# A change to a kernel

A Trainium2 kernel in raw Bass. Each change is traced through the code before it is run; then its result is given, and at the end why.

## The inputs

From the reference program:

~~~python
D_MODEL = 2048
BATCH = 1
SEQ = 512
DEPTH = 2
DEC_BATCH = 1
DEC_SEQ = 64
PAST_LEN = 256
CHUNK = 64
D_MIX = D_MODEL
HEAD_DIM = 128
D_LRU = D_MIX // 2
LRU_BLOCKS = 8
LRU_BLOCK = D_LRU // LRU_BLOCKS
CONV_W = 4
LRU_C = 8.0
D_BAND = D_MIX // 4
N_BAND_HEADS = D_BAND // HEAD_DIM
BAND_PAST_CHUNKS = 8
BAND_PAST = BAND_PAST_CHUNKS * CHUNK
REL_CLIP = 256
D_DSA = D_MIX - D_LRU - D_BAND
N_DSA_HEADS = D_DSA // HEAD_DIM
N_IDX_HEADS = 16
IDX_DIM = 64
TOPK_MAX = 256
Q_BLOCK = 128
ROPE_THETA = 500000.0
ROPE_FRAC = 4
EPS = 1e-6
NEG = -1e30
SPLITS = (D_LRU, D_LRU, D_BAND, D_BAND, D_BAND, D_BAND, D_DSA, D_DSA, D_DSA, D_DSA,
          N_IDX_HEADS * IDX_DIM, IDX_DIM, N_IDX_HEADS)
D_IN = sum(SPLITS)
kernel_name = 'hybrid_streaming_encoder_step'
_drawn_inputs = setup_inputs
def setup_inputs(seed: int = 0) -> dict:
    key = jax.random.key(seed)
    ks = jax.random.split(key, 32)
    f32 = jnp.float32
    def nrm(k, shape, s):
        return jax.random.normal(k, shape, f32) * s
    band_rows = min(BAND_PAST, PAST_LEN)
    return {
        'x_prompt': nrm(ks[0], (BATCH, SEQ, D_MODEL), 1.0),
        'x_sample': nrm(ks[1], (DEC_BATCH, DEC_SEQ, D_MODEL), 1.0),
        'c_prompt': nrm(ks[2], (BATCH, D_MODEL), 1.0),
        'c_sample': nrm(ks[3], (DEC_BATCH, D_MODEL), 1.0),
        'state_conv': nrm(ks[4], (DEPTH, DEC_BATCH, CONV_W - 1, D_LRU), 1.0),
        'state_lru': nrm(ks[5], (DEPTH, DEC_BATCH, D_LRU), 0.5),
        'cache_band_k': nrm(ks[6], (DEPTH, DEC_BATCH, band_rows, N_BAND_HEADS, HEAD_DIM), 1.0),
        'cache_band_v': nrm(ks[7], (DEPTH, DEC_BATCH, band_rows, N_BAND_HEADS, HEAD_DIM), 1.0),
        'cache_dsa_k': nrm(ks[8], (DEPTH, DEC_BATCH, PAST_LEN, N_DSA_HEADS, HEAD_DIM), 1.0),
        'cache_dsa_v': nrm(ks[9], (DEPTH, DEC_BATCH, PAST_LEN, N_DSA_HEADS, HEAD_DIM), 1.0),
        'cache_dsa_idx_k': nrm(ks[10], (DEPTH, DEC_BATCH, PAST_LEN, IDX_DIM), 1.0),
        'g_norm': 1.0 + nrm(ks[11], (DEPTH, D_MODEL), 0.02),
        'w_ada': nrm(ks[12], (DEPTH, D_MODEL, 3 * D_MODEL), 0.5 * D_MODEL ** -0.5),
        'b_ada': nrm(ks[13], (DEPTH, 3 * D_MODEL), 0.02),
        'w_in': nrm(ks[14], (DEPTH, D_MODEL, D_IN), D_MODEL ** -0.5),
        'conv_w': nrm(ks[15], (DEPTH, CONV_W, D_LRU), CONV_W ** -0.5),
        'conv_b': nrm(ks[16], (DEPTH, D_LRU), 0.02),
        'w_rg': nrm(ks[17], (DEPTH, LRU_BLOCKS, LRU_BLOCK, LRU_BLOCK), LRU_BLOCK ** -0.5),
        'b_rg': nrm(ks[18], (DEPTH, D_LRU), 0.02),
        'w_ig': nrm(ks[19], (DEPTH, LRU_BLOCKS, LRU_BLOCK, LRU_BLOCK), LRU_BLOCK ** -0.5),
        'b_ig': nrm(ks[20], (DEPTH, D_LRU), 0.02),
        'lru_lambda': jax.random.uniform(ks[21], (DEPTH, D_LRU), f32, 4.3, 9.0),
        'rel_bias': nrm(ks[22], (DEPTH, N_BAND_HEADS, 2 * REL_CLIP + 1), 0.5),
        'g_branch': 1.0 + nrm(ks[23], (DEPTH, D_MIX), 0.02),
        'w_out': nrm(ks[24], (DEPTH, D_MIX, D_MODEL), D_MIX ** -0.5),
        'g_final': 1.0 + nrm(ks[25], (D_MODEL,), 0.02),
    }
def setup_inputs(seed=0):
    import zlib
    import numpy as np
    out = dict(_drawn_inputs(seed))
    spreads = {}
    factors = {'b_rg': 8.0, 'b_ig': 7.882, 'g_branch': 6.601, 'g_final': 2.725}
    for name, (base, spread) in spreads.items():
        noise = np.random.default_rng([zlib.crc32(name.encode()), seed]).standard_normal(out[name].shape)
        drawn = base * np.exp(spread * noise) if base else spread * noise
        out[name] = __import__('jax').numpy.asarray(drawn.astype(out[name].dtype))
    for name, factor in factors.items():
        out[name] = (out[name] * factor).astype(out[name].dtype)
    return out
~~~

## The kernel

This version passes the check below. Parts that the changes do not touch are left out, as marked.

~~~python
from contextlib import ExitStack
import concourse.bass as bass
import numpy as np
from concourse import mybir
F32 = mybir.dt.float32
F32R = mybir.dt.float32r
BF16 = mybir.dt.bfloat16
ALU = mybir.AluOpType
ACT = mybir.ActivationFunctionType
AX = mybir.AxisListType
P = 128
D_MODEL, SEQ, DEC, PAST, DEPTH = 2048, 512, 64, 256, 2
KT = D_MODEL // P
T = SEQ + DEC
HALF = T // 2
# ... lines 16 to 18 left out
CHUNK, CONV_W, EPS, NEG, TAKEN = 64, 4, 1e-6, -1e30, -3e38
# ... lines 20 to 24 left out
QI = 1
LRU = QI + 8
HEAD = LRU + 2 * G
OUT = HEAD + 8 * 4
# ... lines 29 to 49 left out
NS = PAST + DEC
# ... lines 51 to 53 left out
ACC = {1: 0, 2: 256, 3: 640, 4: 1152}
SEL = {0: 0, 1: 128, 2: 384, 3: 768, 4: 1280}
NK = {0: 128, 1: 256, 2: 384, 3: 512, 4: NS}
# ... lines 57 to 61 left out
def build(nc, inp, out, scratch):
    with ExitStack() as ctx:
# ... lines 64 to 84 left out
        acc = sb("acc", [P, 1472])
# ... lines 86 to 88 left out
        top8 = sb("top8", [P, 3, 8])
# ... lines 90 to 94 left out
        ident = sb("ident", [P, P])
# ... lines 96 to 99 left out
        vec2_of = [sb(f"vec2_{n}", [P, 48]) for n in range(DEPTH)]
# ... lines 101 to 135 left out
        vrow_of = [v[:, 0:2 * P].rearrange("p (a n) -> p a n", a=2) for v in (acc, qi_raw)]
# ... lines 137 to 156 left out
        misc = ctx.enter_context(nc.psum_tensor("misc", [P, 4, 512], F32))
        s_ps = [misc[:, 0, :], misc[:, 1, :]]
        t_ps = misc[:, 2, :]
        o_ps = misc[:, 3, :]
# ... lines 161 to 165 left out
        xt_read = sem("xt_read")
# ... lines 167 to 174 left out
        sel_ready = sem("sel_ready")
# ... lines 176 to 201 left out
        evac = sem("evac")
# ... lines 203 to 213 left out
        t_read = sem("t_read", 1)
# ... lines 215 to 238 left out
        rel_out = sem("rel_out")
# ... lines 240 to 246 left out
        def hold(eng, s, value):
            eng.wait_ge(s, value + start[s.name])
            if not isinstance(value, int):
                eng.sem_inc(ticks, 1)
# ... lines 251 to 265 left out
        def key_cols(b):
            return slice(0, NK[b]) if b < 4 else slice(SEQ, KEYS)
        PARTS = ((0, SEQ, 0), (SEQ, T, 1))
        T_EV = 3 + 8 * 8 + 4
# ... lines 270 to 275 left out
        def _(sp):
            for s, n in started:
                sp.sem_inc(s, n)
            for dst, src in (
                (ident[:, :], inp["ident"]),
                (c_row[0:KT], inp["c_prompt"].rearrange("a (r p) -> (a r) p", p=P)),
                (c_row[KT:2 * KT], inp["c_sample"].rearrange("a (r p) -> (a r) p", p=P)),
            ):
                sp.dma_start(dst, src).then_inc(c_in, 16)
            sp.dma_start(ones[:, :], inp["ones"]).then_inc(ones_in, 16)
            for i in range(10):
                b, slot, cols = i % 5, i % 5, slice(i // 5 * XC, (i // 5 + 1) * XC)
                if i >= 5:
                    sp.wait_ge(xt_read, 2 * (i - 4))
                src = inp["x_prompt"][0, b * P:(b + 1) * P, cols] if b < 4 else inp["x_sample"][0][:, cols]
                sp.dma_start(x_row[slot][0:src.shape[0], :], src).then_inc(x_in[slot], 16)
            for dst, src in (
                (swap_i[:, :], inp["swap_i"]), (swap_d[:, :], inp["swap_d"]),
                (lbf[0:8, 0:384], inp["rel_bias"].rearrange("l h n -> (l h) n")[:, REL - P + 1:]),
            ):
                sp.dma_start(dst, src).then_inc(const_in, 16)
            def load_front(l, n):
# ... lines 298 to 300 left out
                sp.dma_start(raw[:, n % RING, :, 0:w], inp["w_in"][l].rearrange("(k p) n -> p k n", p=P)
                             [:, c * KC:(c + 1) * KC, col:col + w]).then_inc(raw_in[n % RING], 16)
            w_ada = inp["w_ada"][0].rearrange("(k p) n -> p k n", p=P)
            for j in range(HALF_ROWS):
                col = (j // 2 + j % 2 * (KT // KC)) * AB
                for s in range(4):
                    if j > 0:
# ... lines 308 to 316 stand in the diff
                w = inp["w_ada"][layer].rearrange("(k p) n -> p k n", p=P)
                n = LATE_AT[l] + i
                if i == 0:
# ... lines 320 to 325 left out
            for l in range(DEPTH):
                w_in = inp["w_in"][l].rearrange("(k p) n -> p k n", p=P)
                w_out = inp["w_out"][l].rearrange("(k p) n -> p k n", p=P)
                def load(w, t, col, width=P, cs=range(4)):
                    for c in cs:
                        hold(sp, lo_ready, chunk_no(l, t, c) + 1 - RING)
                        sp.dma_start(raw[:, c, :, 0:width],
                                     w[:, c * KC:(c + 1) * KC, bass.ds(col, width)]).then_inc(raw_in[c], 16)
# ... lines 334 to 338 left out
                sp.dma_start(rope[:, :, :], inp["rope_i"]).then_inc(rope_in, 16)
                sp.dma_start(ci[:, :, :], inp["cache_dsa_idx_k"][l, 0].rearrange("(b p) n -> p b n", p=P))\
# ... lines 341 to 348 left out
                for g in range(G):
                    load(w_in, LRU + 2 * g, COL_XA + g * P, cs=(0, 1))
                    if 5 + 2 * g < LATE[l]:
                        load_late(l, 5 + 2 * g)
                    load(w_in, LRU + 2 * g, COL_XA + g * P, cs=(2, 3))
                    load(w_in, LRU + 1 + 2 * g, COL_ZA + g * P, cs=(0, 1))
                    if 6 + 2 * g < LATE[l]:
                        load_late(l, 6 + 2 * g)
                    load(w_in, LRU + 1 + 2 * g, COL_ZA + g * P, cs=(2, 3))
                    hold(sp, gates_made, l * G + g)
                    sp.dma_start(w_rg[:, :], inp["w_rg"][l, g]).then_inc(gate_w_in, 16)
                    sp.dma_start(w_ig[:, :], inp["w_ig"][l, g]).then_inc(gate_w_in, 16)
                def load_head_extras(h, values):
# ... lines 362 to 364 left out
                    else:
                        hold(sp, y_neg, (l * 8 + h) * 5)
                        if h < HEADS:
                            sp.dma_start(bias, scratch["windows"][l * HEADS + h]).then_inc(bias_in, 16)
                    src = inp[f"cache_{kind}_{'v' if values else 'k'}"][l, 0, :, h % HEADS, :]
                    sp.dma_start(cv if values else ck, src.rearrange("(b p) n -> p b n", p=P))\
                        .then_inc(cv_in if values else ck_in, 16)
                for h in range(8):
# ... lines 373 to 378 left out
                    if h == HEADS - 1:
                        sp.dma_start(rope[0:32, :, :], inp["rope_d"]).then_inc(rope_in, 16)
# ... lines 381 to 392 left out
                load(w_out, OUT, 0)
                load_head_extras(7, True)
                load(w_out, OUT + 1, P)
                load(w_out, OUT + 2, 2 * P, cs=(0, 1, 2))
                hold(sp, norm_x, (l + 1) * 2 * KT)
                for s in range(4):
                    sp.dma_start(x_old[s], scratch["x_keep"][l, :, s]).then_inc(old_in[s], 16)
                load(w_out, OUT + 2, 2 * P, cs=(3,))
                load(w_out, OUT + 3, 3 * P)
                with sp.Fori(1, 4) as jj:
                    for s in range(4):
                        hold(sp, x_new, l * KT + 4 * jj + (s - 3))
                        sp.dma_start(x_old[s], scratch["x_keep"][l, :, 4 * jj + s]).then_inc(old_in[s], 16)
                        load(w_out, OUT + s + 4 * jj, jj * 512 + s * P)
            hold(sp, o_made, DEPTH * 40)
            sp.dma_start(g_row, bass.AP(inp["g_final"].tensor, 0, [[0, P], [1, D_MODEL]])).then_inc(g_in, 16)
# ... lines 409 to 422 left out
        def _(pool):
# ... lines 424 to 440 left out
            for l in range(DEPTH):
# ... lines 442 to 446 left out
                with pool.Fori(FRONT, OUT + 1) as t:
                    split(l, t)
                lower(l, KT, 0, G + HEADS)
                split(l, OUT + 1, cs=(0, 1, 2))
                lower(l, KT, G + HEADS, KT)
                split(l, OUT + 1, cs=(3,))
                with pool.Fori(OUT + 2, TILES) as t:
                    split(l, t)
        @block.tensor
        def _(pe):
            pe.wait_ge(c_in, 48)
            pe.wait_ge(psum_clear, 1)
            pe.transpose(proj[0][:, 0, 0:32], c_row, ident[0:32, 0:32]).then_inc(vec_made, 1)
            def turn_x(e):
# ... lines 461 to 464 left out
                if e >= 4:
                    pe.wait_ge(xt_read, e - 3)
                for k in range(4):
                    c = (e % 2 * 4 + k) * P
                    m = pe.transpose(misc[:, e % 4, k * P:k * P + n], x_row[slot][0:n, c:c + P],
                                     ident[0:n, 0:n])
                m.then_inc(xt_made, 1)
            def add_up(k):
                pe.wait_ge(x_squared, k + 1)
                for half in range(2):
                    m = pe.matmul(proj[0][:, half, 0:HALF], ones[:, :],
                                  squares[k % 4][:, half * HALF:(half + 1) * HALF],
                                  start=(k == 0), stop=(k == KT - 1))
                m.then_inc(square_used if k < KT - 1 else ss_made, 1)
            for e in range(12):
                turn_x(e)
            pe.wait_ge(ones_in, 16)
            pe.wait_ge(c_ready, 1)
# ... lines 483 to 490 stand in the diff
                                  start=True, stop=True)
                m.then_inc(ss_made, 1)
            def modulate(j, s):
                if s == 0 and j > 0:
                    hold(pe, ada_read, j)
                hold(pe, ada_in[s], (j + 1) * 16)
                for kk in range(KC):
                    m = pe.matmul(o_ps[32 * kk:32 * kk + 2, :], sc[:, s * KC + kk, :],
                                  ada_w[:, s, kk, :], start=(s == 0), stop=(s == 3),
                                  tile_position=(0, 32 * kk), skip_group_check=True)
                m.then_inc(ada_used, 1)
            def turn_modulation(j):
                hold(pe, ada_read, j + 1)
                if j > 1:
                    hold(pe, ada_added, j // 2)
                for i in range(AB // P):
                    m = pe.matmul(t_ps[:, 256 + j * 8 + 2 * i:258 + j * 8 + 2 * i],
# ... lines 508 to 526 stand in the diff
                        if c == 0:
                            pe.wait_ge(bank_free[b], l * USES[b] + use + 1)
                        if acts is not None:
                            pe.wait_ge(h_low_g, (l * 2 * KT + acts + (c + 1) * KC) // 2)
                            pe.wait_ge(h_low_v, (l * 2 * KT + acts + (c + 1) * KC) // 2)
                        pe.wait_ge(lo_ready, chunk_no(l, t, c) + 1 + RING)
                        for kk in range(KC):
                            k = c * KC + kk
                            for half in range(2):
                                cols = slice(half * HALF, (half + 1) * HALF)
                                dst = proj[b][0:width, half, 0:HALF]
                                pe.matmul(dst, w_hi[:, c, kk, 0:width], act_hi[:, k, cols],
                                          start=(k == 0), stop=False)
                                pe.matmul(dst, w_hi[:, c, kk, 0:width], act_lo[:, k, cols],
                                          start=False, stop=False)
                            for half in range(2):
                                cols = slice(half * HALF, (half + 1) * HALF)
                                m = pe.matmul(proj[b][0:width, half, 0:HALF], w_lo[:, c, kk, 0:width],
                                              act_hi[:, k, cols], start=False, stop=(k == KT - 1))
                        m.then_inc(chunks_used, 1)
                def quarter(n, kk):
                    c, t = n // FRONT, n % FRONT
                    k, at, w = c * KC + kk, n % RING, front_width(n)
                    if t == 0:
                        pe.wait_ge(h_low_g, l * KT + k // 2 + 1)
                        if k > 0:
                            pe.wait_ge(h_low_v, l * KT + (k + 1) // 2)
                    if n < 2:
                        pe.wait_ge(bank_free[1 - n], l * USES[1 - n] + 1)
                    if n == 2 and l > 0:
                        hold(pe, r_ready, l * 5)
                    if kk == 0:
                        pe.wait_ge(lo_ready, l * CHUNKS + n + 1 + RING)
                    for half in range(2):
                        cols = slice(half * HALF, (half + 1) * HALF)
                        dst = front[t][0:w, half, 0:HALF]
                        pe.matmul(dst, w_hi[:, at, kk, 0:w], act_hi[:, k, cols], start=(k == 0), stop=False)
                        pe.matmul(dst, w_hi[:, at, kk, 0:w], act_lo[:, k, cols], start=False, stop=False)
                    for half in range(2):
                        cols = slice(half * HALF, (half + 1) * HALF)
                        m = pe.matmul(front[t][0:w, half, 0:HALF], w_lo[:, at, kk, 0:w], act_hi[:, k, cols],
                                      start=False, stop=(k == KT - 1))
                    if kk == KC - 1:
                        m.then_inc(chunks_used, 1)
                def late_unit(i, u, b):
                    n = LATE_AT[l] + i
                    hold(pe, late_in[u], 16 * (n + 1))
                    for r in range(2):
                        for half in range(2):
                            for kk in range(KC):
                                k = r * KC + kk
                                m = pe.matmul(proj[b][32 * kk:32 * kk + 2, half, A_ROW:A_ROW + P],
                                              sc[:, u * 8 + k, :], late_w[:, u, k, half * P:(half + 1) * P],
                                              start=False, stop=(u == 1 and r == 1),
                                              tile_position=(0, 32 * kk), skip_group_check=True)
# ... lines 582 to 596 left out
                def swap(t_evac, b, perm, src, n, keys=False):
                    hold(pe, evac, l * OUT + t_evac + 1)
                    parts = ((0, 0, 0, HALF), (1, 0, HALF, T)) if not keys else \
                        ((0, 0, 0, HALF), (1, 0, HALF, SEQ), (1, SEQ - HALF, NEW_K, KEYS))
                    for half, at_, a, z in parts:
# ... lines 602 to 604 left out
                def t_event(e):
                    hold(pe, t_read, l * T_EV + e)
                def score(q, b, first=False):
                    hold(pe, roped, l * 17 + q + 2)
                    for hh in range(2):
                        e = 2 * (b - 1) + hh
                        hold(pe, idx_read, l * 64 + (8 * q + e - 3 if not first or e > 3 else 0))
                        rows = slice(64 * hh, 64 * hh + 64)
                        pe.matmul(idx_ps[e % 4][0:NQ[b], 0:NK[b]], qi_rot[rows, q_cols(b)],
                                  ki_t[rows, key_cols(b)], start=True, stop=True).then_inc(idx_made, 1)
                if l > 0:
                    hold(pe, x_whole, l)
                    hold(pe, bank_free[0], l * USES[0])
                    sum_squares(proj[0], sqx)
# ... lines 619 to 635 stand in the diff
                swap(KI, 1, swap_i[0:64, 0:64], ki_raw, 64)
                hold(pe, ci_in, (l + 1) * 16)
                hold(pe, ada_added, 4)
                t_event(0)
                for b in range(2):
                    m = pe.transpose(t_ps[0:64, b * P:(b + 1) * P], ci[:, b, :], ident[:, :])
                m.then_inc(t_made, 1)
                for kk in range(KC):
                    quarter(11, kk)
# ... lines 645 to 647 left out
                for b in range(5):
                    m = pe.transpose(t_ps[0:NQ[b], b * 80:b * 80 + 80], ki_raw[0:80, q_cols(b)],
                                     ident[0:80, 0:80])
# ... lines 651 to 653 left out
                hold(pe, t_read, l * T_EV + 2)
                hold(pe, evac, l * OUT + QI + 2)
# ... lines 656 to 682 left out
                def gates(g):
# ... lines 684 to 686 left out
                    for n, w in enumerate((w_rg, w_ig)):
# ... lines 688 to 692 left out
                def recurrent_block(g, first=False):
                    if first:
                        chunks(LRU, 1, 4, (0,))
                        score(6, 3)
                        chunks(LRU, 1, 4, (1,))
# ... lines 698 to 701 left out
                        chunks(LRU, 1, 4, (2,))
                        score(7, 1)
                        chunks(LRU, 1, 4, (3,))
                        score(7, 2)
                        chunks(LRU + 1, 0, 5, (0,))
                        score(7, 3)
                        chunks(LRU + 1, 0, 5, (1,))
                        score(7, 4)
                        late(7, 0)
                        chunks(LRU + 1, 0, 5, (2, 3))
# ... lines 712 to 802 left out
                for h in range(9):
                    for s in range(8):
# ... lines 805 to 822 left out
                        elif s == 6:
                            hold(pe, stat_ready, l + 1)
                            pe.transpose(t_ps[0:64, 0:P], stat[:, :, :].rearrange("p a g -> p (a g)"),
                                         ident[:, :]).then_inc(t_made, 1)
# ... lines 827 to 865 left out
        def _(act):
            for l in range(DEPTH):
                for n, (name, row, rows) in enumerate((
# ... lines 869 to 873 left out
                )):
                    src = inp[name][l]
# ... lines 876 to 878 left out
                    act.dma_start(vrow_of[l][row:row + rows, int(n > 6), :], src).then_inc(vec_in, 16)
# ... lines 880 to 894 left out
            for k in range(KT):
                if k % 8 == 0:
                    act.wait_ge(xt_read, 10 * (k // 8 + 1))
                hold(act, square_used, k - 3 if k > 3 else 0)
                act.activation(squares[k % 4], xy[:, k, :], ACT.Square).then_inc(x_squared, 1)
            def keep_first(c):
                act.dma_start(scratch["x_keep"][0][:, c * KC:(c + 1) * KC], xy[:, c * KC:(c + 1) * KC, :])\
# ... lines 902 to 904 left out
            act.dma_start(scratch["rows"], lbf[0:8, 0:640]).then_inc(rel_out, 16)
            for l in range(DEPTH):
# ... lines 907 to 926 left out
                def take(t, b, pairs, free):
                    for dst, src in pairs:
                        act.activation(dst, src, ACT.Copy)
                    act.drain().then_inc(evac, 1)
                    if free:
                        act.drain().then_inc(bank_free[b], 1)
                def t_take(e, pairs):
                    hold(act, t_made, l * T_EV + e + 1)
                    for dst, src in pairs:
                        act.activation(dst, src, ACT.Copy)
                    act.drain().then_inc(t_read, 1)
                for c in range(5):
# ... lines 939 to 941 left out
                        keep_first(c)
                    for n in FRONT_CHUNKS[c]:
                        upper_front(n)
# ... lines 945 to 958 stand in the diff
                upper(QI + 2, (0,))
                t_take(0, [(ki_t[64 * n:64 * n + 64, SEQ:NEW_K], t_ps[0:64, 0:2 * P]) for n in range(2)])
                upper(QI + 2, (1,))
# ... lines 962 to 971 left out
                t_take(1, [(kw_tok[:, 0:4, :], t_ps[:, 0:320].rearrange("p (b n) -> p b n", b=4)),
                           (kw_tok[0:DEC, 4, :], t_ps[0:DEC, 320:400])])
                act.dma_start(out["p_dsa_idx_k"][l, 0].rearrange("(b p) n -> p b n", p=P),
# ... lines 975 to 981 stand in the diff
                    take(QI + q, b, [(halves(qi_raw[:, :]), wide(proj[b]))], False)
                def relus(q, b, first=False):
                    for hh in range(2):
# ... lines 985 to 987 left out
                        act.activation(relu[e % 4][0:NQ[b], 0:NK[b]], idx_ps[e % 4][0:NQ[b], 0:NK[b]],
# ... lines 989 to 1017 left out
                def take_input(g):
                    tile_made(act, l, LRU + 2 * g)
                    hold(act, conv_ready, l * G + g)
                    hold(act, pad_ready, l + 1)
                    take(LRU, 1, [(lb[0][:, 3:3 + HALF], proj[1][:, 0, 0:HALF]),
                                  (lb[0][:, 3 + HALF:3 + SEQ], proj[1][:, 1, 0:SEQ - HALF]),
                                  (lb[0][:, S0 + 3:S0 + 3 + DEC], proj[1][:, 1, SEQ - HALF:HALF])], True)
                def take_gate_path(t, b, n):
# ... lines 1026 to 1028 left out
                    act.drain().then_inc(evac, 1)
                def gates(g):
                    hold(act, gates_made, l * G + g + 1)
                    hold(act, sq_used, l * SQ_U + g)
                    for n in range(2):
                        act.activation(lb[2 + n][:, 0:W].rearrange("p (a n) -> p a n", a=2),
                                       misc[:, 2 * n:2 * n + 2, 0:WH], ACT.Tanh, scale=0.5,
                                       bias=hb[:, n, bass.ds(g, 1)])
                    act.drain().then_inc(gates_read, 1)
                    act.activation(lb[4][:, 0:W], lb[2][:, 0:W], ACT.Tanh,
                                   scale=sp_[:, 4, bass.ds(g, 1)], bias=sp_[:, 4, bass.ds(g, 1)])
                    act.activation(lb[5][:, 0:W], lb[2][:, 0:W], ACT.Exp,
                                   scale=sp_[:, 5, bass.ds(g, 1)], bias=sp_[:, 5, bass.ds(g, 1)])
# ... lines 1042 to 1050 left out
                def recurrent_block(g, first=False):
                    if first:
                        upper(LRU + 1, (0,))
                        relus(6, 3)
                        upper(LRU + 1, (1,))
                        relus(6, 4)
                        upper(LRU + 1, (2,))
                        relus(7, 1)
                        upper(LRU + 1, (3,))
                        take_input(0)
                        relus(7, 2)
                        upper(LRU + 2, (0,))
                        relus(7, 3)
# ... lines 1064 to 1069 stand in the diff
                        upper(LRU + 1 + 2 * g, (2, 3))
                        take_input(g)
                        upper(LRU + 2 + 2 * g, (0, 1))
                        square_states(g - 1)
                        upper(LRU + 2 + 2 * g, (2, 3))
                    take_gate_path(LRU + 1 + 2 * g, 0, g)
# ... lines 1076 to 1078 left out
                def head_side(h, s):
                    q, k = q_t[h % 2], k_t[h % 2]
                    kind = "band" if h < HEADS else "dsa"
                    def exp(b):
                        hold(act, y_neg, l * 40 + 5 * h + b + 1)
                        x = s_sb[b % 2][0:NQ[b], 0:NK[b]]
# ... lines 1085 to 1087 left out
                    def take_turned(b, e):
                        hold(act, o_made, l * 40 + 5 * h + max(b - 1, 0))
                        if b < 4:
                            t_take(t_no(h, e), [(p_t[b % 2][:, 0:NK[b]], t_ps[:, 0:NK[b]])])
                        else:
                            t_take(t_no(h, e), [
                                (p_t[0][:, 0:2 * P].rearrange("p (b n) -> p b n", b=2)[:, :, 0:DEC],
                                 t_ps[:, 0:2 * P].rearrange("p (b n) -> p b n", b=2)[:, :, 0:DEC]),
                                (p_t[0][0:DEC, 2 * P:2 * P + DEC], t_ps[0:DEC, 2 * P:2 * P + DEC])])
                    def give(name, dst, tile):
                        act.dma_start(dst, tile).then_inc(tok_out, 16)
                    if s == 0:
                        hold(act, tok_out, l * TOK + 64 * h)
                        t_take(t_no(h, 0), [(k_tok[:, 0:4, :], t_ps.rearrange("p (b n) -> p b n", b=4))])
# ... lines 1102 to 1105 left out
                    elif s == 1:
                        t_take(t_no(h, 1), [(v_tok[:, 0:4, :], t_ps.rearrange("p (b n) -> p b n", b=4))])
# ... lines 1108 to 1115 left out
                    elif s == 4:
                        t_take(t_no(h, 4), [(k_tok[0:DEC, 4, :], t_ps[0:DEC, 0:P]),
                                        (v_tok[0:DEC, 4, :], t_ps[0:DEC, P:2 * P]),
                                        (k[:, SEQ:NEW_K], t_ps[:, 2 * P:4 * P])])
# ... lines 1120 to 1126 left out
                    elif s == 7:
# ... lines 1128 to 1130 left out
                        act.activation(sq[:, 0:SEQ], o_ps[:, 0:SEQ], ACT.Square).then_inc(o_read_a, 1)
                        if h == 7:
                            act.drain().then_inc(sq_made, 1)
                    elif s == 8:
                        hold(act, o_read_v, l * 16 + 2 * h + 2)
                        act.activation(sq[:, SEQ:T], o_ps[:, 0:DEC], ACT.Square)
                        act.drain().then_inc(o_read_a, 1)
                        act.drain().then_inc(sq_made, 1)
                def take_head(h, part):
# ... lines 1140 to 1145 left out
                    if part == 2 and h > 0:
                        hold(act, t_made, l * T_EV + t_no(h - 1, 4) + 1)
# ... lines 1148 to 1160 left out
                for h in range(9):
                    for s in range(8):
# ... lines 1163 to 1177 left out
                        elif s == 6:
                            hold(act, stat_out, l * 64)
                            t_take(2, [(stat_r[:, :], t_ps[0:64, 0:P])])
                            for n, name in enumerate(("p_conv", "p_lru", "s_conv", "s_lru")):
                                rows = slice((0, 24, 32, 56)[n], (24, 32, 56, 64)[n])
# ... lines 1183 to 1185 left out
                                act.dma_start(dst, stat_r[rows, :]).then_inc(stat_out, 16)
# ... lines 1187 to 1191 left out
                        if h == 8 and 2 <= s < 5:
                            upper(OUT + 1, (s - 2,))
# ... lines 1194 to 1201 left out
                upper(OUT + 1, (3,), more=3)
                def out_tile(j, last=False, first=False):
                    if not last and not first:
                        upper(OUT + 1 + j, range(4))
                    square(l * SQ_U + KT + 1 + j, xy[:, j, :] if isinstance(j, int)
                           else xy[:, bass.ds(j, 1), :].rearrange("p a n -> p (a n)"),
                           x_new, l * KT + j + 1)
                    act.dma_start(scratch["x_keep"][l + 1, :, j], xy[:, j, :] if isinstance(j, int)
                                  else xy[:, bass.ds(j, 1), :].rearrange("p a n -> p (a n)"))\
# ... lines 1211 to 1220 left out
        def _(dve):
# ... lines 1222 to 1228 left out
            dve.memset(selm[0:CHUNK, CHUNK:P], NEG)
# ... lines 1230 to 1241 left out
            for e in range(20):
                b, k4 = e // 2 % 5, e // 10 * 2 + e % 2
                n = P if b < 4 else DEC
                dve.wait_ge(xt_made, e + 1)
                dve.tensor_copy(xy[:, 4 * k4:4 * k4 + 4, b * P:b * P + n],
                                misc[:, e % 4, :].rearrange("p (k n) -> p k n", k=4)[:, :, 0:n])\
                    .then_inc(xt_read, 1)
            dve.drain()
            dve.memset(o_ps, 0.0)
            dve.tensor_tensor(sel[:, :], ident[:, 0:2], ident[:, 32:34], ALU.add)
            for a in (64, 96):
                dve.drain()
                dve.tensor_tensor(sel[:, :], sel[:, :], ident[:, a:a + 2], ALU.add)
            dve.drain().then_inc(sel_ready, 1)
            dve.wait_ge(const_in, CONSTS * 16)
# ... lines 1257 to 1271 left out
            def read_rows(j):
                hold(dve, ada_used, 4 * j + 4)
                if j > 1:
                    hold(dve, ada_turned, j - 1)
                dve.tensor_copy(ada_row[j % 2], o_ps).then_inc(ada_read, 1)
            def vectors(l):
                vec1, vec2, sp_ = vec1_of[l], vec2_of[l], sp_of[l]
# ... lines 1279 to 1300 left out
                dve.drain()
                tt(p_, p_, m_, ALU.add)
                dve.drain()
# ... lines 1304 to 1313 stand in the diff
                for a in range(2):
                    tt(mod[:, j0:j1, a], src[:, :, a], vec1[:, j0:j1], ALU.add)
            def scale_up(mod, vec1, j0, j1):
                for a in range(2):
# ... lines 1318 to 1324 stand in the diff
                add_bias(mod, vec1, j0, j1, made[:, 2 * j0:2 * j0 + KC, :])
                add_bias(mod, vec1, KT + j0, KT + j1, made[:, 2 * j0 + KC:2 * j1, :])
                dve.drain().then_inc(ada_added, 1)
                scale_up(mod, vec1, KT + j0, KT + j1)
                dve.drain()
            for l in range(DEPTH):
                mod, vec1, vec2, hg = mod_of[l], vec1_of[l], vec2_of[l], hg_of[l]
# ... lines 1332 to 1338 left out
                hold(dve, r_ready, l * 5 + 1)
                if l == 0:
                    for c in range(4):
# ... lines 1342 to 1353 stand in the diff
                            vectors(c - 1)
                else:
                    for k in range(KT):
# ... lines 1357 to 1368 left out
                def late_take(i, b):
                    n = LATE_AT[l] + i
                    if i < LATE[l]:
                        hold(dve, late_used, 2 * n + 2)
                        dve.tensor_copy(late_row[n % 2].rearrange("p (a n) -> p a n", a=2),
                                        proj[b][:, :, A_ROW:A_ROW + P])
                    if i > 0:
                        hold(dve, late_turned, n)
                        src = proj[b][:, 0, A_MOD:A_MOD + 4].rearrange("p (j a) -> p j a", a=2)
                        if i <= AT:
                            add_bias(mod, vec1, 2 * KT + 2 * (i - 1), 2 * KT + 2 * i, src)
                        else:
                            add_bias(mod_of[1], vec1_of[1], 2 * (i - 1 - AT), 2 * (i - AT), src)
                    dve.drain().then_inc(late_read, 1)
# ... lines 1383 to 1387 left out
                dve.memset(acc[:, :], 0.0)
                def rotate(n, raw_parts, rot, b):
                    hold(dve, swapped, l * 17 + n + 1)
                    rows = rot.shape[0]
                    tt(halves(rot), wide(proj[b])[0:rows], halves(rope[0:rows, 1, :]), ALU.mult)
                    dve.drain().then_inc(bank_free[b], 1)
                    for x, a, z in raw_parts:
                        tt(x, x, rope[0:rows, 0, a:z], ALU.mult)
# ... lines 1396 to 1400 left out
                def take_rows(q, b):
                    hold(dve, evac, l * OUT + QI + q + 1)
                    late_take(q - 2, b)
                def query(q, b, first=False):
                    if not first:
                        hold(dve, idx_made, l * 64 + 8 * q)
                    rotate(q + 1, [(qi_raw[:, :], 0, T)], qi_rot[:, :], b)
                    tt(qi_rot[:, :], qi_rot[:, :], qi_raw[:, :], ALU.add)
                    dve.drain().then_inc(roped, 1)
                def add_scores(q, b):
                    for hh in range(2):
                        e = 2 * (b - 1) + hh
                        hold(dve, idx_read, l * 64 + 8 * q + e + 1)
                        a = acc[0:NQ[b], ACC[b]:ACC[b] + NK[b]]
                        stt(a, relu[e % 4][0:NQ[b], 0:NK[b]],
                            kw_tok[0:NQ[b], b, bass.ds(IDX_DIM + 2 * q + hh, 1)], a, ALU.mult, ALU.add)\
# ... lines 1417 to 1455 stand in the diff
                    state = vec2[:, V2["state_conv"]:V2["state_conv"] + 3 * G]\
                        .rearrange("p (j g) -> p j g", g=G)
                    dve.tensor_copy(lb[0][:, S0:S0 + 3], state[:, :, bass.ds(g, 1)]
                                    .rearrange("p j a -> p (j a)"))
                    hold(dve, evac, l * OUT + LRU + 2 * g + 1)
                    dve.drain()
                    x, y = lb[0], conv_y[g % 2][:, 0:W]
                    dve.tensor_copy(stat[:, 0:3, bass.ds(g, 1)].rearrange("p j a -> p (j a)"),
                                    x[:, SEQ:SEQ + 3])
                    dve.tensor_copy(stat[:, 4:7, bass.ds(g, 1)].rearrange("p j a -> p (j a)"),
                                    x[:, S0 + DEC:S0 + DEC + 3])
                    dve.tensor_scalar(y, x[:, 0:W], col(vec1, V1["conv_w"], g), col(vec1, V1["conv_b"], g),
                                      ALU.mult, ALU.add)
                    for j in range(1, CONV_W):
# ... lines 1470 to 1475 stand in the diff
                    dve.drain().then_inc(bank_free[b], 1)
                    dve.drain().then_inc(zs_ready, 1)
                def tile(v, j):
                    if isinstance(j, int):
                        return v[:, j, :]
                    return v[:, bass.ds(j, 1), :].rearrange("p a n -> p (a n)")
                def recur(g):
# ... lines 1483 to 1496 left out
                    dve.tensor_copy(stat[:, 3, bass.ds(g, 1)], t[:, SEQ - 1:SEQ])
                    dve.tensor_copy(stat[:, 7, bass.ds(g, 1)], t[:, S0 + DEC - 1:S0 + DEC])
# ... lines 1499 to 1503 left out
                def recurrent_block(g, first=False):
                    for _ in range(2):
                        best((1, 2, 3), P)
                    if g == 1:
                        hold(dve, idx_made, (l + 1) * 64)
# ... lines 1509 to 1516 stand in the diff
                        late_take(7 + 2 * g, 0)
                recurrent_block(0, True)
                for g in range(1, G):
                    recurrent_block(g)
                def head_side(h, s):
                    def logits(b):
                        turned = t_no(h - 1, 7) if b < 2 else t_no(h, {2: 2, 3: 3, 4: 5}[b])
                        hold(dve, t_made, l * T_EV + turned + 1)
                        hold(dve, s_made, l * 40 + 5 * h + b + 1)
                        if h >= HEADS:
                            mask = selm[0:NQ[b], SEL[b]:SEL[b] + NK[b]]
                        elif b < 4:
                            mask = bias[:, 0:NK[b]][:, ::-1]
                        else:
                            mask = bias[0:DEC, CHUNK:CHUNK + NS][:, ::-1]
                        x = s_sb[b % 2][0:NQ[b], 0:NK[b]]
                        stt(x, s_ps[b % 2][0:NQ[b], 0:NK[b]], -SCALE, mask, ALU.mult, ALU.subtract)
# ... lines 1534 to 1536 left out
                    def normalise(b):
# ... lines 1538 to 1541 left out
                        x = s_sb[b % 2][0:NQ[b], 0:NK[b]]
# ... lines 1543 to 1555 left out
                    elif s in (7, 8):
# ... lines 1557 to 1559 left out
                        stt(y, o_ps[:, 0:z - a], hg[:, G + h:G + h + 1], y, ALU.mult, ALU.mult)
# ... lines 1561 to 1576 left out
                for h in range(9):
                    for s in range(8):
                        t = HEAD + 4 * h + s // 2
                        if h == 0 and s == 1:
                            if LATE[l] > AT:
                                hold(dve, evac, l * OUT + HEAD + 1)
                                late_take(LATE[l] - 2, t % 2)
                            recur(G - 1)
                            dve.drain().then_inc(stat_ready, 1)
                        if h == 0 and s == 3:
                            if LATE[l] > AT:
                                hold(dve, evac, l * OUT + HEAD + 2)
                                late_take(LATE[l] - 1, t % 2)
                            for _ in range(TOPK_S // 8):
                                best((4,), DEC)
                            for b in (1, 2, 3, 4):
                                dve.tensor_scalar(selm[0:NQ[b], SEL[b]:SEL[b] + NK[b]],
                                                  acc[0:NQ[b], ACC[b]:ACC[b] + NK[b]],
                                                  0.5 * TAKEN, NEG, ALU.is_gt, ALU.mult)
                            dve.drain()
                        if h == 6 and s < 4:
                            hold(dve, t_made, l * T_EV + t_no(5, s))
# ... lines 1599 to 1601 left out
                            dve.drain().then_inc(t_read, 1)
# ... lines 1603 to 1605 left out
                        if HEADS <= h < 8 and s in (2, 4):
                            part = s // 2 - 1
                            x = (q_t if part == 0 else k_t)[h % 2][0:32]
                            parts = [(x, 0, T)] if part == 0 else \
# ... lines 1610 to 1720 left out
def kernel(**inputs):
# ... lines 1722 to 1733 left out
    scratch = {
        "rows": nc.dram_tensor("rel_rows", (8, 640), F32, kind="Internal").ap(),
        "windows": nc.dram_tensor("rel_windows", (8, P, 512), F32, kind="Internal").ap(),
        "x_keep": nc.dram_tensor("x_keep", (DEPTH + 1, P, KT, T), F32, kind="Internal").ap(),
# ... lines 1738 to 1741 left out
~~~

## The check

Each version is built for the chip and then run in the instruction-level simulator with its race detector on. The run must end, and the outputs must be finite and agree with the reference within bounds. A version can fail by a data race, a semaphore race, a deadlock, NaN or inf, wrong values, a read of memory that it has not written, or a refusal by the build. The simulator fills memory that was never written with NaN and refuses most reads of bytes that still belong to an earlier tile. The race detector takes semaphore waits and drains, with what follows from them, as order. Queue order serves between TensorE's matmuls and transposes, except in the row-tile case below; on another engine it does not order a compute instruction's write after an earlier compute instruction's read, whatever the distance. It also counts as data races, when nothing orders them, two engines on one PSUM bank and 32-partition quadrant, reads included; two matmuls from different row tiles of one tiling mode into one bank and quadrant; and two Pool instructions in which different Q7 cores both read or both write the same 16 partitions, the cores being counted from each operand's start partition. A wait on an engine's compute instruction covers its earlier compute instructions. Most reads of SBUF or PSUM bytes last written under another tensor's name are refused, padding included.

## Change 1, to the kernel above

~~~diff
--- before.py
+++ after.py
@@ -308,9 +308,9 @@
                         hold(sp, ada_used, 4 * j + s - 3)
                     sp.dma_start(ada_w[:, s], w_ada[:, s * KC:(s + 1) * KC, col:col + AB])\
                         .then_inc(ada_in[s], 16)
-                if j == 1:
+                if j == 2:
                     sp.wait_ge(xt_read, 20)
-                for n in ((), (0, 1, 2, 3), (4, 5, 6, 7), (), (), (8, 9), (), (10, 11))[j]:
+                for n in ((), (), (0, 1, 2, 3), (4, 5, 6, 7), (), (8, 9), (), (10, 11))[j]:
                     load_front(0, n)
             def load_late(l, i):
                 layer, col = (l, 2 * D_MODEL + AW * i) if i < AT else (l + 1, AW * (i - AT))
@@ -483,8 +483,7 @@
             for e in range(12, 20):
                 turn_x(e)
                 add_up(e - 12)
-            for k in range(8, KT):
-                add_up(k)
+            pe.wait_ge(xt_read, 20)
             def sum_squares(ps, src):
                 for half in range(2):
                     m = pe.matmul(ps[:, half, 0:HALF], ones[:, :], src[:, half * HALF:(half + 1) * HALF],
@@ -508,19 +507,23 @@
                                   ada_row[j % 2][:, i * P:(i + 1) * P],
                                   sel[:, :], start=True, stop=True)
                 m.then_inc(ada_turned, 1)
-            pe.wait_ge(xt_read, 20)
-            pe.wait_ge(sel_ready, 1)
+            for s in range(4):
+                add_up(2 * s + 8)
+                add_up(2 * s + 9)
+                modulate(0, s)
             hold(pe, vec_in, DEPTH * 160)
             for n in range(DEPTH):
                 pe.transpose(t_ps[:, n * P:(n + 1) * P], vrow_of[n][:, 0, :], ident[:, :])
-                m = pe.transpose(o_ps[:, 48 * n:48 * n + 48], vrow_of[n][0:48, 1, :], ident[0:48, 0:48])
+                m = pe.transpose(t_ps[:, 320 + 48 * n:368 + 48 * n], vrow_of[n][0:48, 1, :], ident[0:48, 0:48])
             m.then_inc(vec_made, 1)
+            for s in range(4):
+                modulate(1, s)
+            pe.wait_ge(sel_ready, 1)
             hold(pe, vec_ready, 1)
-            for j in range(2):
-                for s in range(4):
-                    modulate(j, s)
             turn_modulation(0)
             turn_modulation(1)
+            for s in range(4):
+                modulate(2, s)
             for l in range(DEPTH):
                 def chunks(t, b, use, cs, width=P, acts=None):
                     for c in cs:
@@ -619,17 +622,14 @@
                 for c in range(3):
                     parts = [(n, kk) for n in range(FRONT * c, FRONT * c + FRONT) for kk in range(KC)]
                     for i in range(4):
-                        if l == 0:
+                        if l == 0 and i == 2:
+                            turn_modulation(2 * c + 2)
+                            turn_modulation(2 * c + 3)
+                        if l == 0 and (i < 2 or c < 2):
                             for s in (2 * i, 2 * i + 1):
-                                modulate(2 * c + 2 + s // 4, s % 4)
-                        quarter(*parts[2 * i])
-                        quarter(*parts[2 * i + 1])
-                    quarter(*parts[8])
-                    if l == 0:
-                        turn_modulation(2 * c + 2)
-                        turn_modulation(2 * c + 3)
-                    for n, kk in parts[9:]:
-                        quarter(n, kk)
+                                modulate(2 * c + 3 + s // 4, s % 4)
+                        for n, kk in parts[3 * i:3 * i + 3]:
+                            quarter(n, kk)
                 for n in (9, 10):
                     for kk in range(KC):
                         quarter(n, kk)
@@ -945,14 +945,6 @@
                     if l == 0 and c == 0:
                         decay(0)
                         decay(1)
-                        act.wait_ge(rel_out, 16)
-                        act.dma_start(scratch["windows"],
-                                      bass.AP(scratch["rows"].tensor, 0, [[640, 8], [1, P], [1, 512]]))\
-                            .then_inc(rel_out, 16)
-                    if l == 0 and c == 3:
-                        act.wait_ge(rel_out, 32)
-                        act.dma_start(scratch["windows"][:, 0:CHUNK, 0:CHUNK], inp["blocked"])\
-                            .then_inc(rel_out, 16)
                 hold(act, chunks_used, l * CHUNKS + 10)
                 hold(act, tok_out, l * TOK)
                 take(KI, 1, [(halves(ki_raw[0:80, :]), wide(proj[1])[0:80])], False)
@@ -975,7 +967,10 @@
                               kw_tok[:, 0:4, 0:IDX_DIM]).then_inc(ki_out, 16)
                 act.dma_start(out["s_dsa_idx_k"][l, 0], kw_tok[0:DEC, 4, 0:IDX_DIM]).then_inc(ki_out, 16)
                 if l == 0:
-                    act.wait_ge(rel_out, 48)
+                    act.wait_ge(rel_out, 16)
+                    act.dma_start(scratch["windows"],
+                                  bass.AP(scratch["rows"].tensor, 0, [[640, 8], [1, P], [1, 512]]))\
+                        .then_inc(rel_out, 16)
                 def take_query(q, b):
                     tile_made(act, l, QI + q)
                     hold(act, roped, l * 17 + q + 1)
@@ -1064,6 +1059,11 @@
                         upper(LRU + 2, (1,))
                         relus(7, 4)
                         upper(LRU + 2, (2, 3))
+                        if l == 0:
+                            act.wait_ge(rel_out, 32)
+                            act.dma_start(scratch["windows"][:, 0:CHUNK, 0:CHUNK], inp["blocked"])\
+                                .then_inc(rel_out, 16)
+                            act.wait_ge(rel_out, 48)
                     else:
                         upper(LRU + 1 + 2 * g, (0, 1))
                         gates(g - 1)
@@ -1304,10 +1304,11 @@
                 dve.tensor_scalar(sp_[:, 4, :], p_, 2.0, None, ALU.mult)
                 dve.tensor_scalar(sp_[:, 5, :], p_, -4.0, None, ALU.mult)
             mean_square(proj[0], r_x, D_MODEL, 1)
+            read_rows(0)
             hold(dve, vec_made, 2)
             for n in range(DEPTH):
                 dve.tensor_copy(vec1_of[n][:, :], t_ps[:, n * P:(n + 1) * P])
-                dve.tensor_copy(vec2_of[n][:, :], o_ps[:, 48 * n:48 * n + 48])
+                dve.tensor_copy(vec2_of[n][:, :], t_ps[:, 320 + 48 * n:368 + 48 * n])
             dve.drain().then_inc(vec_ready, 1)
             made = t_ps[:, 256:256 + 4 * KT].rearrange("p (j a) -> p j a", a=2)
             def add_bias(mod, vec1, j0, j1, src):
@@ -1318,7 +1319,6 @@
                     stt(mod[:, j0:j1, a], mod[:, j0:j1, a], 1.0,
                         vec1[:, V1["g_norm"] + j0 - KT:V1["g_norm"] + j1 - KT], ALU.add, ALU.mult)
             def take_modulation(c):
-                read_rows(2 * c)
                 read_rows(2 * c + 1)
                 mod, vec1, j0, j1 = mod_of[0], vec1_of[0], c * KC, (c + 1) * KC
                 hold(dve, ada_turned, 2 * c + 2)
@@ -1342,12 +1342,15 @@
                         hold(dve, x_first[c], 16)
                         for k in range(c * KC, (c + 1) * KC):
                             tt(xy[:, k, :], xy[:, k, :], r_x, ALU.mult)
+                        dve.drain()
                         take_modulation(c)
                         for k in range(c * KC, (c + 1) * KC):
                             for a, z, w in PARTS:
                                 dve.tensor_scalar(xy[:, k, a:z], xy[:, k, a:z], mod[:, KT + k, w:w + 1],
                                                   mod[:, k, w:w + 1], ALU.mult, ALU.add)
                             dve.drain().then_inc(norm_x, 1)
+                        if c < 3:
+                            read_rows(2 * c + 2)
                         lower(c * KC + 1, 0)
                         lower(c * KC + 3, 0)
                         if c in (1, 2):
@@ -1417,39 +1420,6 @@
                             .then_inc(relu_used, 1)
                         if hh == 0:
                             dve.drain()
-                query(0, 0, True)
-                hold(dve, t_read, l * T_EV + 2)
-                add_scores(0, 1)
-                add_scores(0, 2)
-                query(1, 0)
-                add_scores(0, 3)
-                add_scores(0, 4)
-                add_scores(1, 1)
-                add_scores(1, 2)
-                for q in range(2, 8):
-                    take_rows(q, (q + 1) % 2)
-                    add_scores(q - 1, 3)
-                    add_scores(q - 1, 4)
-                    query(q, (q + 1) % 2)
-                    add_scores(q, 1)
-                    add_scores(q, 2)
-                hold(dve, evac, l * OUT + LRU + 1)
-                late_take(6, 1)
-                add_scores(7, 3)
-                add_scores(7, 4)
-                dve.drain()
-                for b in (1, 2, 3):
-                    end = ACC[b] + NK[b]
-                    dve.memset(acc[0:CHUNK, end - CHUNK:end], NEG)
-                dve.drain()
-                def best(blocks, rows):
-                    for n, b in enumerate(blocks):
-                        dve.max(top8[0:rows, n, :], acc[0:rows, ACC[b]:ACC[b] + NK[b]])
-                    dve.drain()
-                    for n, b in enumerate(blocks):
-                        a = acc[0:rows, ACC[b]:ACC[b] + NK[b]]
-                        dve.match_replace(a, top8[0:rows, n, :], a, TAKEN)
-                    dve.drain()
                 def col(v, base, g):
                     return v[:, bass.ds(base + g, 1)]
                 def convolve(g):
@@ -1470,6 +1440,40 @@
                         dve.drain()
                         stt(y, x[:, j:j + W], col(vec1, V1["conv_w"] + j * G, g), y, ALU.mult, ALU.add)
                     dve.drain().then_inc(conv_ready, 1)
+                query(0, 0, True)
+                hold(dve, t_read, l * T_EV + 2)
+                add_scores(0, 1)
+                add_scores(0, 2)
+                query(1, 0)
+                add_scores(0, 3)
+                add_scores(0, 4)
+                add_scores(1, 1)
+                add_scores(1, 2)
+                for q in range(2, 8):
+                    take_rows(q, (q + 1) % 2)
+                    add_scores(q - 1, 3)
+                    add_scores(q - 1, 4)
+                    query(q, (q + 1) % 2)
+                    add_scores(q, 1)
+                    add_scores(q, 2)
+                hold(dve, evac, l * OUT + LRU + 1)
+                late_take(6, 1)
+                convolve(0)
+                add_scores(7, 3)
+                add_scores(7, 4)
+                dve.drain()
+                for b in (1, 2, 3):
+                    end = ACC[b] + NK[b]
+                    dve.memset(acc[0:CHUNK, end - CHUNK:end], NEG)
+                dve.drain()
+                def best(blocks, rows):
+                    for n, b in enumerate(blocks):
+                        dve.max(top8[0:rows, n, :], acc[0:rows, ACC[b]:ACC[b] + NK[b]])
+                    dve.drain()
+                    for n, b in enumerate(blocks):
+                        a = acc[0:rows, ACC[b]:ACC[b] + NK[b]]
+                        dve.match_replace(a, top8[0:rows, n, :], a, TAKEN)
+                    dve.drain()
                 def gate_path(t, b, dst):
                     hold(dve, evac, l * OUT + t + 1)
                     stt(halves(dst), halves(z_t[:, :]), 1.0, wide(proj[b]), ALU.add, ALU.mult)
@@ -1509,8 +1513,8 @@
                     if 0 < g and 6 + 2 * g <= LATE[l]:
                         hold(dve, evac, l * OUT + LRU + 2 * g + 1)
                         late_take(6 + 2 * g, 1)
-                    convolve(g)
                     if not first:
+                        convolve(g)
                         recur(g - 1)
                     gate_path(LRU + 1 + 2 * g, 0, tile(xy, g))
                     if 7 + 2 * g <= LATE[l]:
~~~

### Trace

1. Hunks, in the diff's order.
- SP: `load_front` for chunks 0–3 moves to j=2 and 4–7 to j=3; the `xt_read` 20 wait moves to j=2.
- PE: `add_up(8..15)` loses its own loop, and the `xt_read` 20 wait moves up in its place.
- PE: `modulate(0, s)` now alternates with `add_up` and writes `o_ps` (misc bank 3). The wait on `sel_ready` moves below `modulate(1, s)`. The vec2 transposes go to `t_ps[:, 320:416]`, and `modulate(2, s)` is added.
- ACT: the two `windows` DMAs and the `rel_out` waits move later.
- DVE: `read_rows(0)` follows `mean_square`; vec2 is copied from `t_ps`; even rows are read after the normalisation; one drain is added.
- DVE: `convolve` is defined earlier, and `convolve(0)` runs before `add_scores(7, 3)`.

2. SP loads. `ada_w` for j=0 has no hold; for j>0 the hold is `ada_used` at `4 * j + s - 3`. For j=3, s=0 that is 9, which is `modulate(2, 0)`. PE issues `modulate(2, ...)` before the layer loop, so this needs no front chunk. For j=4, s=0 the value is 13, `modulate(3, 0)`, in the loop at c=0, i=0. Chunks 0–3 are requested at j=2, ahead of that. The holds inside `load_front` are left out (lines 298–300), so nothing is concluded from them.

3. Added `modulate(0, s)` and `o_ps`. The write is `pe.matmul(o_ps[32 * kk:32 * kk + 2, :], ...)`, across bank 3, one pair of partitions in each quadrant. Earlier users of bank 3 are `turn_x(e)` with e%4 = 3 (3, 7, 11, 15, 19). DVE copies those out and increments `xt_read`. The new `pe.wait_ge(xt_read, 20)` covers the last copy, e=19. That much is ordered.

4. DVE then goes on: `dve.drain()`, `dve.memset(o_ps, 0.0)`, the `sel` adds, and `dve.drain().then_inc(sel_ready, 1)`. The memset comes after the increment of `xt_read` to 20, so that value says nothing about it. Question: what does PE wait on, between there and `modulate(0, 0)`, that follows the memset? The old code had `pe.wait_ge(sel_ready, 1)` before any `modulate`; the new code places it after `modulate(1, 3)`.

5. The candidates, one by one.
- `add_up(8)` and `add_up(9)` wait on `x_squared` 9 and 10. ACT raises these after `act.wait_ge(xt_read, 20)` at k=8 and after `square_used`, which PE increments. Neither follows the memset.
- A hidden ACT wait in lines 880–894 cannot help: those lines precede Square k=0. `add_up(0)` needs that Square and stands before `turn_x(13)`. The memset waits through `xt_made` 20 for `turn_x(19)`, so anything before Square 0 precedes the memset.
- `hold(pe, ada_in[0], 16)` is met by the DMA for j=0, issued with no hold inside its j=0 trip. SP's earlier `xt_read` waits reach only 10.
- `hold(pe, ada_read, j)` is skipped at j=0.
- `ones_in`, `c_ready` and `psum_clear` are waited for before `turn_x(12)`, hence before the memset can start.
No edge remains from the memset to `modulate(0, 0)`.

6. What follows: the memset of [128, 512] in bank 3 and PE matmuls into the same bank, all four quadrants, are unordered write against write. The Trainium skill's PSUM page says that TensorE writes and VectorE accesses on one bank and quadrant must be guarded by semaphores. In time the memset will probably finish during the Squares of k=8 and 9, but duration is not order. If it did land late, it would zero a partial sum.

7. Could `modulate(1, s)` be ordered even so? It waits on `ada_read` 1 from `read_rows(0)`, which sits behind the memset in DVE order, and a wait on an engine's compute instruction covers its earlier compute instructions. So only the j=0 matmuls are exposed. `turn_modulation(0)` reads `sel` after the `sel_ready` wait.

8. `t_ps` columns. vec1 takes 0:256, `made` takes 256:320 (256 + 7·8 + 8 = 320), vec2 takes 320:368 and 368:416. These are disjoint, and 416 fits in 512 fp32. The vec transposes overwrite what `turn_x` left at e=18, which `xt_read` 20 covers. DVE reads after `vec_made` 2, and PE writes `t_ps` again after `hold(pe, vec_ready, 1)`. Closed by that line.

9. Could the new interleaving lock? `read_rows(0)` needs `ada_used` 4. PE gets there through `add_up(15)` and `modulate(0, 3)`, without DVE beyond `xt_read`. `modulate(1, 0)` needs `ada_read` 1; `turn_modulation(1)` needs 2, from `read_rows(1)` in `take_modulation(0)`, which needs `ada_used` 8. `modulate(2, s)` needs 2. `read_rows(2)` comes after the c=0 normalisation and needs `ada_used` 12.

10. Loop c=0: i=0 and 1 issue `modulate(3, 0..3)` with `ada_read` 3; i=2 issues turns 2 and 3, needing `ada_read` 4 from `read_rows(3)` at `ada_used` 16, already issued; then `modulate(4, 0..3)`. At c=1: `modulate(5)`, turns 4 and 5, `modulate(6)`. At c=2: `modulate(7)`, turns 6 and 7, and the `c < 2` test stops there. DVE's `read_rows(7)` at c=3 finds `ada_used` 32. The counts agree, with no cycle. Each c still runs `parts[3*i:3*i+3]`, 12 quarters for i=0..3, provided that FRONT·KC is 12; FRONT = 3 fits `for n in (9, 10)` following.

11. `rel_out`: 16 from `rows`, 32 from the windows copy, 48 from `blocked`, each waited for before the next in the printed ACT code. The blocked write still follows the windows write. SP's hold right before the `bias` load is on `y_neg`; where the call stands is in lines 373–378, left out.

12. `convolve(0)`: its `evac` wait is `l * OUT + LRU + 1`, the same value waited for two lines above. ACT's take of that input does not need `add_scores(7, 3)`, so it adds no cycle. It drains between taps and increments `conv_ready` once; the `if not first` branch keeps g=0 from running twice. The drain before `take_modulation` only adds order.

13. Weighing: the one fault found is the unordered pair in steps 4–6, present on every schedule because no chain of waits joins memset and matmul. Deadlock, the `t_ps` layout and `rel_out` show no printed fault. The values would likely be right in the simulated timing, so the race detector should be what stops the run. The forecast is a data race on `o_ps`, PSUM bank 3, between `dve.memset(o_ps, 0.0)` and the first `modulate(0, s)`.

Verdict before the run: it fails with a data race (chance of passing: 4 in 100).

### Result

The version failed with a data race.

~~~text
PsumBankConflict: PSUM bank conflict (core 0): PE WRITE(misc) and the earlier DVE WRITE(misc) both use PSUM bank 7, partitions 0-31, and nothing orders them: the earlier instruction is DVE instruction #32 and engine PE is only synchronized with DVE instructions through #31.
Prior Instruction I-22099 : DVE Memset out=[dt.float32@misc_set+1536:[[2048, 128], [1, 512]]] mode=Const constant=0 
Current Instruction I-2240 :  PE Matmult wait:S[ada_in0]>=16 out=[dt.float32@misc_set+1536:[[2048, 2], [1, 512]]] in=[dt.float32@work_set:[[8192, 128], [1, 512]], dt.float32@sc_set:[[32, 128], [1, 2]]] start_tensor_calc=True stop_tensor_calc=False tile_size=(128, 32) tile_position=(0, 0) 
~~~

## Trying a fix

Steps 4 to 6 found it: misc_set+1536 is column 3·512, `o_ps`; DVE #32 is its `memset`, PE covers only #31, and the matmul with `ada_in0` >= 16 is `modulate(0, 0)`. Waiting on `sel_ready` before the first `modulate` supplies the edge.

~~~diff
--- before.py
+++ after.py
@@ -508,4 +508,5 @@
                                   sel[:, :], start=True, stop=True)
                 m.then_inc(ada_turned, 1)
+            pe.wait_ge(sel_ready, 1)
             for s in range(4):
                 add_up(2 * s + 8)
@@ -519,5 +520,4 @@
             for s in range(4):
                 modulate(1, s)
-            pe.wait_ge(sel_ready, 1)
             hold(pe, vec_ready, 1)
             turn_modulation(0)
~~~

The increment of `sel_ready` follows the memset in DVE order, through a drain. DVE needs only `xt_made` 20 for it, which PE raises before the wait, so no cycle arises in the printed code. No count changes. The risk is a second fault behind the first: `convolve(0)` now raises `conv_ready` before the last scores are added, and `rel_out` is waited for later; left-out users of both may have leaned on the old order. Chance of passing: 69 in 100.

The patched version passed the check.

The pass confirms that the moved `sel_ready` wait cures the fault; the patched version was not run on a chip. The wait also holds back `add_up(8)` and `add_up(9)`, which need no memset, and covers the `sel` adds; after `add_up(9)` it would serve too. "DVE needs only `xt_made` 20" guesses at left-out lines 1222 to 1228 and 1230 to 1241. The raised risks did not show.

## Why change 1 failed

The deciding rule is in the check and on the Trainium skill's PSUM page: two engines on one bank and quadrant need a semaphore. Before the change, `pe.wait_ge(sel_ready, 1)` stood before every `modulate`. That page measures a TensorE write against a VectorE write as `PSUM_COLLISION`, so a chip is exposed whenever the timing overlaps. No chip run is shown.

The trace in hindsight. Steps 4 and 5 decided it, and the message confirms them. Step 13 names the place wrongly as PSUM bank 3: `o_ps` is bank 3 within `misc`, and the message gives it as PSUM bank 7. Recounted: SP's early `xt_read` waits end at 2·(9−4) = 10, ACT's at k=8 is 20, `made` ends at column 320 and vec2 at 416, and `ada_used` ends at 32. The doubts on `load_front`, the place of the `bias` load's call and FRONT rested on left-out lines; the patched version differs only in where `sel_ready` is waited for, and the simulator found no fault in it. The late-memset outcome of step 6 was not run.

To carry over. When matmuls into a PSUM bank are moved ahead of a wait, list every access by the other engine that the wait covered, including one placed after the increment of the wait that takes over.
